# A change to a kernel

A Trainium2 kernel in raw Bass. Each change is traced through the code before it is run; then its result is given, and at the end why.

## The inputs

From the reference program:

~~~python
D_MODEL = 1024
BATCH = 1
SEQ = 512
DEPTH = 1
MIX_A = D_MODEL // 2
MIX_B = D_MODEL - MIX_A
CHUNK = 128
A_GROUPS = 4
A_GROUP_DIM = MIX_A // A_GROUPS
B_HEAD_DIM = 64
B_HEADS = MIX_B // B_HEAD_DIM
LORA_W = 64
LORA_A = 64
LORA_G = 160
RWKV_COLS = 3 * MIX_B + LORA_W + LORA_A + LORA_G
IN_COLS = 2 * MIX_A + RWKV_COLS
FFN_HIDDEN = ((8 * D_MODEL + 3 * 256 - 1) // (3 * 256)) * 256
ALPHA = (2 * DEPTH) ** 0.25
BETA = (8 * DEPTH) ** -0.25
LN_EPS = 1e-5
GN_EPS = 64e-5
D_MIX = D_MODEL
D_NSA = D_MIX // 2
D_CONV = D_MIX - D_NSA
HEAD_DIM = 64
N_HEADS = D_NSA // HEAD_DIM
N_KV = 2
REP = N_HEADS // N_KV
KV_W = N_KV * HEAD_DIM
N_GATES = 3 * N_HEADS
D_IN = D_NSA + 6 * KV_W + N_GATES + 3 * D_CONV
L_CMP = 32
S_CMP = 16
L_SLC = 64
N_SEL = 16
WINDOW = 512
Q_BLOCK = 128
CMP_HIDDEN = 256
CONV_W = 3
D_FF = 2816
N_BUCKETS = 32
MAX_DIST = 128
RMS_EPS = 1e-6
NEG = -1e30
FORCE_BONUS = 1e4
_drawn_inputs = setup_inputs
def setup_inputs(seed=0):
    out = dict(first_inputs(seed))
    for name, value in second_inputs(seed + 1).items():
        if name != "x":
            out[name + "_2"] = value
    return out
def setup_inputs(seed=0):
    import zlib
    import numpy as np
    out = dict(_drawn_inputs(seed))
    spreads = {}
    factors = {'b_ada': 2.867,
     'sg_ln_g': 8.0,
     'sg_ln_b': 38.459,
     'b_s': 4.264,
     'w_up': 7.739,
     'a0': 8.0,
     'k_k': 36.487,
     'k_a': 8.0,
     'lnx_g': 8.0,
     'lnx_b': 40.588,
     'pe_cmp_k_2': 3.769}
    for name, (base, spread) in spreads.items():
        noise = np.random.default_rng([zlib.crc32(name.encode()), seed]).standard_normal(out[name].shape)
        drawn = base * np.exp(spread * noise) if base else spread * noise
        out[name] = jnp.asarray(drawn.astype(out[name].dtype))
    for name, factor in factors.items():
        out[name] = (out[name] * factor).astype(out[name].dtype)
    return out
~~~

## The kernel

This version passes the check below. Parts that the changes do not touch are left out, as marked.

~~~python
import math
import numpy as np
import concourse.bass as bass
from concourse import mybir
F32 = mybir.dt.float32
F32R = mybir.dt.float32r
ACT = mybir.ActivationFunctionType
ALU = mybir.AluOpType
AX_X = mybir.AxisListType.X
P = 128
SEQ = 512
TT = SEQ // P
DM = 1024
KC = DM // P
# ... lines 15 to 17 left out
CH = 32
NCH = P // CH
FFN = 2816
FT = FFN // P
# ... lines 22 to 48 left out
        at, n = CONSTS[name]
# ... lines 50 to 55 left out
    half = (j // 16) == (i // 16)
# ... lines 57 to 73 left out
    win = [("lora0", ((lora, 256),)), ("lora1", ((lora + 160, 128),))]
# ... lines 75 to 91 left out
    for part, name in ((1, "cg"), (2, "xt"), (0, "bg")):
# ... lines 93 to 98 left out
UNITS = weight_units()
UNIT_AT = {u[0]: n for n, u in enumerate(UNITS)}
UNIT_SIZE = [u[3] * sum(w for _, w in u[4]) for u in UNITS]
UNIT_START = [sum(UNIT_SIZE[:n]) for n in range(len(UNITS) + 1)]
SPLIT_UNITS = [n for n, u in enumerate(UNITS) if u[1] != "w_ada"]
# ... lines 104 to 110 stand in the diff
    def done(self, ins, sem=None):
        sem = self.own if sem is None else sem
        self.count[sem.name] = self.count.get(sem.name, 0) + 1
        ins.then_inc(sem, 1)
        self.last = (sem, self.count[sem.name])
    def settle(self):
        self.eng.wait_ge(*self.last)
    def step(self, ins, sem=None):
        self.done(ins, sem)
        self.settle()
class Banks:
    def __init__(self):
        self.fills = [0] * 8
        self.drains = {"dve": [0] * 8, "act": [0] * 8}
        self.of = {}
        self.turn = 0
        self.shared = range(4, 8)
    def add(self, name, bank=None, dve=0, act=0, unit=None):
# ... lines 129 to 131 left out
        before = {e: self.drains[e][bank] for e in self.drains}
# ... lines 133 to 136 left out
        after = {e: self.drains[e][bank] for e in self.drains}
        self.of[name] = (bank, self.fills[bank] if unit is None else SPLIT_AT[UNIT_AT[unit]] + 1, before, after,
                         unit is not None)
def plan_banks():
    b = Banks()
    turn = [0]
    def dense(name, drains):
        pair = 2 * (turn[0] % 2)
        turn[0] += 1
        for j, drain in enumerate(drains):
            b.add((name, j), pair + j, unit=name if j == len(drains) - 1 else None, **drain)
    def dense_rows(name, last_unit, act=0):
# ... lines 149 to 156 left out
        dense(name, drains=[dict(dve=1, act=1)] * (1 if name == "lora1" else 2))
        if name == "lora0":
            b.add("bias", act=1)
        for step in EARLY.get(name, ()):
            plan_prep(b, *step)
    for name in ("pv0", "pv1", "pu0", "pu1"):
        dense(name, drains=[dict(act=1)] * 2)
        for step in EARLY.get(name, ()):
            plan_prep(b, *step)
    b.shared = range(8)
    for kind, *args in CHUNK_SCHEDULE:
# ... lines 168 to 184 left out
            for h in range(2):
                b.add(("y", args[0], h), dve=1)
# ... lines 187 to 199 stand in the diff
                            ("bonus", 13, dict(dve=1)), ("g", 13, dict(act=1))):
        if at == part:
# ... lines 202 to 248 left out
        for n, (stage, q) in enumerate(STAGE_ORDER):
# ... lines 250 to 260 left out
    for n, step in enumerate(chain):
# ... lines 262 to 267 left out
    for part in range(7):
        order += [("norm", 2, part), ("norm", 3, part)]
        if part in (1, 2, 3, 4, 5):
# ... lines 271 to 280 left out
FIRST_UNITS = ("cmp", "q0", "q1", "slc", "win", "gates")
# ... lines 282 to 284 left out
    return [(st, slot - lag) for st, lag in (("scores", 0), ("turn2", 2), ("values", 3))
            if 0 <= slot - lag < len(ITEMS)]
# ... lines 287 to 295 stand in the diff
            kv = "k" if name == "q1" else "v"
            if name == "win":
                b.add(("turn_v", "slc"), act=1)
# ... lines 299 to 302 left out
    for n, name in enumerate(SLOT_UNITS):
        dense(name, drains=[dict(act=1) if name[:2] == "cg" else dict(dve=1)] * 2)
# ... lines 305 to 307 left out
                b.add((st, item), **(dict(act=1) if by_act else dict(dve=1)))
# ... lines 309 to 316 stand in the diff
def build(nc, src, out):
# ... lines 318 to 321 left out
    def place(name, shape, dt=F32, at=None):
        size = (4 * int(np.prod(shape[1:])) + 31) // 32 * 32
        if at is None:
            at = byte["at"]
            byte["at"] += size
        t = nc.alloc_sbuf_tensor_at(name, list(shape), dt, offset=at)
        return t, at + size
# ... lines 329 to 333 left out
    act_at = byte["at"]
    slots_at = act_at - 2 * SPLIT * 8192
    act_hi, _ = place("act_hi", [P, KC, SEQ], F32R)
    act_lo, _ = place("act_lo", [P, KC, SEQ], F32R)
    xres, _ = place("xres", [P, TT, DM])
    acc, _ = place("acc", [P, 2 * DM])
    pc, _ = place("params", [P, N_COLS])
    omu, _ = place("one_minus_mu", [P, N_MU])
    oka, _ = place("one_minus_ka", [P, 4])
    affine, _ = place("affine", [P, 4, KC])
    modc, _ = place("mod_columns", [P, 2 * KC])
    ident, _ = place("ident", [P, P])
    bd64, _ = place("bd64", [P, P])
    stats, _ = place("stats", [P, 2, 6])
    mv, _ = place("mean_var", [P, TT, 2])
    rstd, _ = place("rstd", [P, TT])
    ones, _ = place("ones", [P, 1])
    bias4, _ = place("bias4", [4, SEQ])
# ... lines 352 to 387 left out
    h_temp, _ = place("h_temp", [P, 2, SEQ], F32, pair_at + 12288)
    rps = [operands[q]["ar"][:, 0, :] for q in range(2)]
    squares_y, turned_y = ([operands[q][n] for q in range(2)] for n in ("kt", "bt"))
    row_a, _ = place("row_a", [P, DM], F32, pair_at)
    row_b, _ = place("row_b", [P, DM], F32, pair_at + 4096)
# ... lines 393 to 396 left out
    relb, _ = place("relb", [P, N_HEADS], F32, z)
# ... lines 398 to 421 left out
    hid_hi, e1 = place("hid_hi", [P, FT, SEQ], F32R, arena)
    hid_lo, e1 = place("hid_lo", [P, FT, SEQ], F32R, e1)
    assert e1 <= nc.sbuf_usable_end, (e1, nc.sbuf_usable_end)
    nxt = arena
    xn2, _ = place("xn2", [P, TT, DM], F32, nxt)
# ... lines 427 to 433 left out
    gate = here("gate", [P, TT, 24])
# ... lines 435 to 456 left out
    row3, z = place("row3", [P, DM], F32, arena + 4 * TT * DM)
    rms_t, z = place("rms_t", [P, DM], F32, z)
    rms_t3, _ = place("rms_t3", [P, DM], F32, z)
    row4, z = place("row4", [P, DM], F32, act_at)
    rms_t2, z = place("rms_t2", [P, DM], F32, z)
    rms_t4, _ = place("rms_t4", [P, DM], F32, z)
    squares, z = place("squares", [P, 2 * TT], F32, byte["small"])
    x_sums, _ = place("x_sums", [P, TT], F32, z)
# ... lines 465 to 467 left out
    drained = {"dve": [sem(f"dve_drained{i}") for i in range(8)],
               "act": [sem(f"act_drained{i}") for i in range(8)]}
    raw_landed = [sem(f"raw_landed{i}") for i in range(RAW)]
    hi_ready, lo_ready, unit_used, ada_used = sem("hi_ready"), sem("lo_ready"), sem("unit_used"), sem("ada_used")
    act_step, dve_step, pool_step = sem("act_step"), sem("dve_step"), sem("pool_step")
    load = {n: sem(f"load_{n}") for n in ("x", "params", "consts", "masks", "gmlp", "rows0", "rows1", "rows2",
                                          "bias", "out", "rel", "tabs", "w1", "strip0", "strip", "rows3", "rows4")}
    S = {n: sem(n) for n in ("silu_c", "future_ready", "ada_used_pe", "ada_scaled", "xn_ready", "affine1", "h_hi", "h_lo", "shift_ready", "lora_ready",
                             "kk_raw", "kk_sq", "cs_ready", "exp_ready", "minus_ready", "r_ready", "ep_ready", "rows_free", "root_ready", "inverse_ready", "norm_root", "prep_ready",
                             "operands_ready", "u_ready", "wst_ready", "pv_ready", "pv_std", "pv_root", "gelu_ready",
                             "r0_ready", "zero_ready", "y_centred", "y_sq", "y_var", "y_norm", "yb_ready",
                             "y_hi", "y_lo", "y_lo_last", "gates_ready", "var1", "root1", "xn2_ready", "affine2", "hid_hi_ready",
                             "hid_ready", "var2", "root2", "x_ready", "x_ready_last", "x_ready2", "offset_ready", "normal_ready", "ss3", "root3", "xn3_ready", "xn3_first", "grow_ready", "strip_ready", "blk_ready", "hc_ready", "low_ready",
                             "zeroed", "cmp_scaled", "exp_done", "gate_ready", "o_ready", "upper_free", "y2_hi", "y2_lo", "squares_ready",
                             "rms_ready", "rms_root", "x_rms_ready", "x_rms_root", "x_inverse", "conv1_ready", "gelu2", "prod2", "hid2_hi", "hid2_lo", "out_ready", "keys_part", "weight_ready")}
    def job(name):
        return bank_of[name]
    def bank(name):
        return banks[job(name)[0]]
    def claim(pe, name):
        b, _, before, _, _ = job(name)
        for e in ("dve", "act"):
            if before[e]:
                pe.wait_ge(drained[e][b], before[e])
    def full_sem(name):
        b, n, _, _, by_unit = job(name)
        return (unit_used if by_unit else filled[b]), n
    def await_full(eng, name):
        eng.wait_ge(*full_sem(name))
# ... lines 497 to 502 stand in the diff
    def drain(name, by):
        return drained[by][job(name)[0]]
    def raw_ready(eng, n):
        eng.wait_ge(raw_landed[n % RAW], 16 * (n // RAW + 1))
    def col(name, j=0):
        return pc[:, COLS[name] + j:COLS[name] + j + 1]
# ... lines 509 to 514 left out
    def head_of(h):
        return slice(h * HD, (h + 1) * HD)
    def piece(t, c):
        return slice(t * P + c * CH, t * P + (c + 1) * CH)
# ... lines 519 to 534 stand in the diff
            a.done(act.activation(values[:].rearrange("p t d -> p (t d)"), bank(("turn_v", name))[:], ACT.Copy),
                   drain(("turn_v", name), "act"))
        def compress(kv):
            j = "kv".index(kv)
# ... lines 539 to 588 left out
        for n, name in enumerate(SLOT_UNITS):
            convert()
            for slot in slots_of(n):
# ... lines 592 to 599 left out
                if 0 <= slot < len(ITEMS):
# ... lines 601 to 604 left out
                    else:
                        a.step(act.activation(scores[x][:, 0:w], scores[x][:, 0:w], ACT.Exp, bias=low[:, x:x + 1],
                                              scale=-1.0, accum_out=den[:, x:x + 1]), S["exp_done"])
# ... lines 608 to 621 left out
        for k in range(PAIRS):
            await_full(act, ("turn_o", k))
            a.done(act.activation(act_hi[:, k, :], bank(("turn_o", k))[:], ACT.Copy), drain(("turn_o", k), "act"))
        act.dma_start(row3[:], src["mix_post"].partition_broadcast(P)).then_inc(load["rows3"], 16)
        def squares_of_rows(stage, e, t, temp):
            if t < TT:
                for j in range(2):
                    await_full(act, (stage, t, j))
                    a.step(act.activation(temp[:, 0:SEQ], bank((stage, t, j))[:], ACT.Square,
                                          accum_out=squares[:, 2 * t + j:2 * t + j + 1]), drain((stage, t, j), "act"))
            if t > 0 and t <= TT:
                act.wait_ge(S["rms_ready"], TT * e + t)
# ... lines 634 to 650 stand in the diff
            name = f"up2_{m}"
            pair = [acc[:, SEQ * (2 * (m % 2) + j):SEQ * (2 * (m % 2) + j) + SEQ] for j in range(2)]
# ... lines 653 to 660 left out
        for n in range(FT // 2):
            convert()
            if n == 0:
                await_full(act, (f"up2_{FT - 1}", 1))
# ... lines 665 to 674 stand in the diff
            if j:
                await_full(dve, ("hidden", "k"))
            for g in range(N_KV):
                rows = slice(HD * g, HD * g + HD)
# ... lines 679 to 781 left out
        for k in range(PAIRS):
            await_full(dve, ("turn_o", k))
            await_drained(dve, ("turn_o", k), "act")
            tt(act_lo[:, k, :], bank(("turn_o", k))[:], act_hi[:, k, :].bitcast(F32), ALU.subtract, sem=drain(("turn_o", k), "dve"))
        def mean_square(stage, t):
            for j in range(2):
                await_drained(dve, (stage, t, j), "act")
            tt(rstd[:, t:t + 1], squares[:, 2 * t:2 * t + 1], squares[:, 2 * t + 1:2 * t + 2], ALU.add)
            ts(rstd[:, t:t + 1], rstd[:, t:t + 1], 1.0 / DM, RMS_EPS, ALU.mult, ALU.add, sem=S["rms_ready"])
        def add_rms(stage, e, t, row, temp, sem):
            dve.wait_ge(S["rms_root"], TT * e + t + 1)
            d.step(V.reciprocal(rstd[:, t:t + 1], rstd[:, t:t + 1]))
            for j in range(2):
                h = slice(SEQ * j, SEQ * j + SEQ)
                stt(temp[:, h], bank((stage, t, j))[:], rstd[:, t:t + 1], row[:, h], ALU.mult, ALU.mult,
# ... lines 797 to 812 stand in the diff
            for j in range(2):
# ... lines 814 to 820 left out
            tt(pair[1], pair[1], pair[0], ALU.mult, sem=S["prod2"])
            dve.wait_ge(S["hid2_hi"], m + 1)
            tt(hid_lo[:, m, :], pair[1], hid_hi[:, m, :].bitcast(F32), ALU.subtract, sem=S["hid2_lo"])
        dve.wait_ge(load["rows4"], 16)
        for s in range(TT + 1):
            if s < TT:
# ... lines 827 to 834 stand in the diff
            pe.wait_ge(load["tabs"], 32)
            pe.wait_ge(S["blk_ready"], 8 * (j + 1))
            claim(pe, ("hidden", kv))
# ... lines 838 to 855 left out
        def gates_features():
            (hi, lo), w = next_unit("gates")
            claim(pe, ("gates", 0))
            for k in range(KC):
                mm = three(bank(("gates", 0))[0:24, :], (hi[:, k, :], lo[:, k, :]), (act_hi[:, k, :], act_lo[:, k, :]),
                           k == 0, k == KC - 1)
            mm.then_inc(full_sem(("gates", 0))[0], 1)
        def turn_v(name):
            last = 1 if name != "gates" else 0
            await_drained(pe, (name, last), "act")
            claim(pe, ("turn_v", name))
            n = 24 if name == "gates" else P
# ... lines 868 to 880 stand in the diff
                compress("k" if name == "q1" else "v")
        turn_v("win")
        turn_v("gates")
# ... lines 884 to 924 left out
        for k in range(PAIRS):
            claim(pe, ("turn_o", k))
            await_drained(pe, ("values", len(ITEMS) - 1), "dve")
            for t in range(TT):
                mm = pe.transpose(bank(("turn_o", k))[:, tok(t)], o[:, t, P * k:P * k + P], ident[:])
            fill(("turn_o", k), mm)
# ... lines 931 to 939 stand in the diff
    W_IN1 = ("lora0", "lora1", "k0", "k1", "r0", "r1", "v0", "v1", "pv0", "pv1", "pu0", "pu1")
    CHUNK_TILES = ((0, 1), (2, 3))
    def finish(sp):
        for t in range(TT):
            sp.wait_ge(S["out_ready"], t + 1)
            sp.dma_start(out[0, tok(t), :], xres[:, t, :]).then_inc(load["out"], 16)
        sp.wait_ge(load["out"], 16 * TT)
    @block.sync
    def _(sp):
        sp.dma_start(pc[:], src["params"]).then_inc(load["params"], 16)
        at, n = CONSTS["ident"]
        sp.dma_start(ident[:], const("ident")).then_inc(load["consts"], 16)
# ... lines 952 to 973 left out
        def times(out, x, y, sem=None):
# ... lines 975 to 1002 left out
    def _(pool):
        o = Order(pool, pool_step)
        def split(units):
            for n in units:
                i, size = SPLIT_AT[n], UNIT_SIZE[n]
                pool.wait_ge(hi_ready, i + 1)
                pool.tensor_tensor(wlo[i % SPLIT][:, :size], raw[n % RAW][:, :size], whi[i % SPLIT][:, :size],
                                   ALU.subtract).then_inc(lo_ready, 1)
# ... lines 1011 to 1023 left out
        for kind, *args in CHUNK_SCHEDULE:
# ... lines 1025 to 1038 left out
            elif kind == "mixer" and args[0] < 2:
                part, at, n = ((uT, 0, 4), (vT, 4, 2))[args[0]]
                pool.wait_ge(S["y_hi"], args[0] + 1)
                o.step(pool.tensor_tensor(act_lo[:, at:at + n, :], part[:, 0:n, :], act_hi[:, at:at + n, :].bitcast(F32),
                                          ALU.subtract), S["y_lo"])
                if args[0] == 0:
# ... lines 1045 to 1056 stand in the diff
        at = [0]
        def convert():
            i = at[0]
            at[0] += 1
            if i == len(SPLIT_UNITS):
                return
            n = SPLIT_UNITS[i]
            raw_ready(act, n)
            if i >= SPLIT:
                act.wait_ge(unit_used, i - SPLIT + 1)
            a.done(act.activation(whi[i % SPLIT][:, :UNIT_SIZE[n]], raw[n % RAW][:, :UNIT_SIZE[n]], ACT.Copy),
                   hi_ready)
        act.wait_ge(load["params"], 16)
        a.done(act.activation(pc[:, COLS["c"]:COLS["c"] + KC], pc[:, COLS["c"]:COLS["c"] + KC], ACT.Silu), S["silu_c"])
# ... lines 1071 to 1077 stand in the diff
        def affine_hi(stage, part):
            if isinstance(part, str):
# ... lines 1080 to 1084 left out
            act.wait_ge(S["affine1"], part // 2 + 1)
            for k in range(KC):
                await_full(act, (stage, k))
                a.done(act.activation(act_hi[:, k, :], bank((stage, k))[:], ACT.Identity,
                                      bias=affine[:, part + 1, k:k + 1], scale=affine[:, part, k:k + 1]),
# ... lines 1090 to 1244 left out
        for kind, *args in CHUNK_SCHEDULE:
# ... lines 1246 to 1255 left out
            elif kind == "mod_rows":
                await_full(act, ("mod_rows", *args))
                a.done(act.activation(acc[:, SEQ * args[0]:SEQ * args[0] + SEQ], bank(("mod_rows", *args))[:], ACT.Copy),
# ... lines 1259 to 1277 stand in the diff
            name = f"up1_{m}"
            await_full(act, (name, 0))
            a.done(act.activation(acc[:, 0:SEQ], bank((name, 0))[:], ACT.Silu), drain((name, 0), "act"))
            await_drained(act, (name, 1), "dve")
# ... lines 1282 to 1323 stand in the diff
        V = dve
        counts = {"ada": 0}
        def ts(out, in0, s1, s2=None, op0=ALU.mult, op1=None, sem=None):
            d.step(V.tensor_scalar(out, in0, s1, s2, op0, op1) if op1 is not None else
                   V.tensor_scalar(out, in0, s1, None, op0), sem)
        def tt(out, a, b, op, sem=None):
            d.step(V.tensor_tensor(out, a, b, op), sem)
        def stt(out, a, s, b, op0, op1, sem=None):
            d.step(V.scalar_tensor_tensor(out=out, in0=a, scalar=s, in1=b, op0=op0, op1=op1), sem)
# ... lines 1333 to 1346 left out
        def offset(t):
            stt(mv[:, t, 0:1], mv[:, t, 0:1], -1.0, rstd[:, t:t + 1], ALU.mult, ALU.mult, sem=S["offset_ready"])
        def normalise():
            ts(rstd[:], mv[:, :, 1], LN_EPS, op0=ALU.add, sem=S["var1"])
            dve.wait_ge(S["root1"], 1)
            d.step(V.reciprocal(rstd[:], rstd[:]))
            for t in range(TT):
                offset(t)
        def affine_row(t, g, b, sem=None):
# ... lines 1356 to 1368 left out
                tt(act_lo[:, k, :], full, act_hi[:, k, :].bitcast(F32), ALU.subtract, sem=S["h_lo"])
        def mod_columns(sums, part, g, b, sh, sc, sem=None):
# ... lines 1371 to 1374 left out
            tt(affine[:, part + 1, :], affine[:, part + 1, :], modc[:, 0:KC], ALU.add, sem=S["affine1"])
# ... lines 1376 to 1395 left out
        def shifted(name, j, dest, mu, sem=None):
# ... lines 1397 to 1461 left out
        def add(name, o, x, y):
            d.done(V.tensor_tensor(o, x, y, ALU.add), drain(name, "dve"))
# ... lines 1464 to 1542 left out
        for kind, *args in CHUNK_SCHEDULE:
# ... lines 1544 to 1561 left out
            elif kind == "mixer" and args[0] >= 2:
                n = args[0]
                dve.wait_ge(S["y_hi"], n + 1)
                tt(act_lo[:, 4 + n, :], vT[:, n, :], act_hi[:, 4 + n, :].bitcast(F32), ALU.subtract, sem=S["y_lo_last"])
        def residual(stage, t, gate, temp):
            for j in range(2):
                h = slice(SEQ * j, SEQ * j + SEQ)
                await_full(dve, (stage, t, j))
                tt(temp[:, h], bank((stage, t, j))[:], gate[:, h], ALU.mult, sem=drain((stage, t, j), "dve"))
            stt(xres[:, t, :], xres[:, t, :], ALPHA, temp[:], ALU.mult, ALU.add)
            layer_stats(t, xres[:, t, :])
            ts(rstd[:, t:t + 1], mv[:, t, 1:2], LN_EPS, op0=ALU.add, sem=S["var1"])
        def inverse(n, t):
# ... lines 1575 to 1596 stand in the diff
            await_drained(dve, (name, 0), "act")
            tt(acc[:, SEQ:2 * SEQ], bank((name, 1))[:], acc[:, 0:SEQ], ALU.mult, sem=drain((name, 1), "dve"))
            dve.wait_ge(S["hid_hi_ready"], m + 1)
            tt(hid_lo[:, m, :], acc[:, SEQ:2 * SEQ], hid_hi[:, m, :].bitcast(F32), ALU.subtract, sem=S["hid_ready"])
            if m < TT:
# ... lines 1602 to 1625 stand in the diff
        def three(o, l, r, first, last):
            pe.matmul(o, l[0], r[0], start=first, stop=False)
            pe.matmul(o, l[0], r[1], start=False, stop=False)
            return pe.matmul(o, l[1], r[0], start=False, stop=last)
        def next_unit(name):
            i = used[0]
            used[0] += 1
            n = SPLIT_UNITS[i]
            assert UNITS[n][0] == name, (UNITS[n][0], name)
            pe.wait_ge(lo_ready, i + 1)
            kc = UNITS[n][3]
            w = UNIT_SIZE[n] // kc
            return [x[i % SPLIT][:, :kc * w].rearrange("p (k n) -> p k n", k=kc) for x in (whi, wlo)], w
        def dense_feature(name, blocks, beside=None, stage=None, upper_first=False):
            (hi, lo), w = next_unit(name)
            def product(j, k, step=None):
                step = k if step is None else step
                c = slice(P * j, P * j + P)
                return three(bank((name, j))[:], (hi[:, k, c], lo[:, k, c]), (act_hi[:, k, :], act_lo[:, k, :]),
                             step == 0, step == KC - 1)
            if stage is not None:
# ... lines 1647 to 1656 stand in the diff
                            mm.then_inc(full_sem((name, j))[0], 1)
# ... lines 1658 to 1670 left out
        def dense_token(name, per_bank):
            (hi, lo), w = next_unit(name)
            for j in range(TT // per_bank):
# ... lines 1674 to 1679 left out
                mm.then_inc(full_sem((name, j))[0], 1)
        def rows_product(stage, n, n_units, weights, parts, t, k, turned=False):
            (hi, lo), (hi_in, lo_in) = weights, parts
            for j in range(2):
                c, f = slice(SEQ * j, SEQ * j + SEQ), 2 * ((n + 2) % 4 if turned else n) + k
                last = n == n_units - 1 and k == 1
                mm = three(bank((stage, t, j))[:], (hi_in[:, f, tok(t)], lo_in[:, f, tok(t)]),
                           (hi[:, k, c], lo[:, k, c]), n == k == 0, last)
                if last:
# ... lines 1689 to 1695 stand in the diff
                if n == n_units - 1:
                    order = [(t, k) for t in range(TT) for k in range(2)]
                elif n == 0 or early:
                    tiles = (TT - 1,) if early else range(TT)
                    order = [(t, k) for k in range(2) for t in tiles]
                if ready is not None and n in ready:
                    pe.wait_ge(*ready[n])
                for t, k in order:
                    if n == k == 0:
                        for j in range(2):
                            claim(pe, (stage, t, j))
# ... lines 1707 to 1712 stand in the diff
            mm.then_inc(filled[job(name)[0]], 1)
        def turn_x(stage, ready, source=xres, features=range(KC), tiles=range(TT)):
            for k in features:
                claim(pe, (stage, k))
            for n, t in enumerate(tiles):
                pe.wait_ge(ready[0], ready[1] + n + 1)
                for k in features:
                    mm = pe.transpose(bank((stage, k))[:, tok(t)], source[:, t, P * k:P * k + P], ident[:])
                    if n == TT - 1:
                        mm.then_inc(filled[job((stage, k))[0]], 1)
# ... lines 1723 to 1735 left out
        def fill(name, mm):
            mm.then_inc(filled[job(name)[0]], 1)
# ... lines 1738 to 1786 left out
            def product(o, l, r, start=True, stop=True):
                return pe.matmul(o, l, r, start=start, stop=stop)
# ... lines 1789 to 1957 left out
        for kind, *args in CHUNK_SCHEDULE:
# ... lines 1959 to 1975 left out
                mod_rows(*args)
# ... lines 1977 to 1988 stand in the diff
    c = lambda v: np.asarray(v).reshape(-1, P).T
# ... lines 1990 to 2005 left out
    parts = []
    for _, matrix, row, tiles, ranges in UNITS:
# ... lines 2008 to 2034 left out
~~~

## The check

Each version is built for the chip and then run in the instruction-level simulator with its race detector on. The run must end, and the outputs must be finite and agree with the reference within bounds. A version can fail by a data race, a semaphore race, a deadlock, NaN or inf, wrong values, a read of memory that it has not written, or a refusal by the build. The simulator fills memory that was never written with NaN and refuses most reads of bytes that still belong to an earlier tile.

## Change 1, to the kernel above

~~~diff
--- before.py
+++ after.py
@@ -104,7 +104,7 @@
 SPLIT_AT = {n: i for i, n in enumerate(SPLIT_UNITS)}
 ADA_PE = (1, 4)
 RAW, SPLIT = 3, 2
-TILE_ORDER = ((0, 1, 3, 2), (0, 1, 2, 3))
+HALF = SEQ // 2
 class Order:
     def __init__(self, eng, own):
         self.eng, self.own, self.count, self.last = eng, own, {}, None
@@ -187,13 +187,18 @@
         elif kind == "norm" and args[1] == 6:
             b.add(("yt", args[0]), act=1)
     b.shared = range(4, 8)
+    def turned_halves(stage, **drains):
+        pair = 2 * (turn[0] % 2)
+        for i, bank in enumerate((pair, pair + 1, 2 - pair, 3 - pair)):
+            b.add((stage, 0, i), bank, **drains)
+        for i in range(KC // 2):
+            b.add((stage, 1, i), KC // 2 + i, **drains)
     dense_rows("mix1", "out1_3")
-    for k in range(KC):
-        b.add(("h2", k), k, dve=1, act=1)
+    turned_halves("h2", dve=2, act=2)
     for m in range(FT):
         dense(f"up1_{m}", drains=[dict(act=1), dict(dve=1)])
     dense_rows("ff1", f"down1_{FT // 2 - 1}")
-    plan_second(b, dense, dense_rows)
+    plan_second(b, dense, dense_rows, turned_halves)
     return b.of
 def plan_prep(b, p, part):
     for name, at, drain in (("z", 0, dict(act=1)), ("a", 0, dict(act=1)), ("kk", 6, dict(dve=1)),
@@ -287,9 +292,8 @@
 def n_keys(item):
     br, _, i = ITEMS[item]
     return (P // S_CMP) * i + P // S_CMP - 1 if br == "cmp" else P * (i + 1)
-def plan_second(b, dense, dense_rows):
-    for k in range(KC):
-        b.add(("h3", k), k, dve=1, act=1)
+def plan_second(b, dense, dense_rows, turned_halves):
+    turned_halves("h3", dve=2, act=2)
     for name in FIRST_UNITS:
         dense(name, drains=[dict(act=1)] * (1 if name == "gates" else 2))
         if name in ("q1", "win"):
@@ -309,8 +313,7 @@
     for k in range(PAIRS):
         b.add(("turn_o", k), act=1, dve=1)
     dense_rows("mix2", "out2_3", act=1)
-    for k in range(KC):
-        b.add(("h4", k), k, dve=1, act=1)
+    turned_halves("h4", dve=2, act=2)
     for m in range(FT):
         dense(f"up2_{m}", drains=[dict(act=1, dve=1)] * 2)
     dense_rows("ff2", f"down2_{FT // 2 - 1}", act=1)
@@ -497,6 +500,11 @@
     def await_drained(eng, name, by):
         b, _, _, after, _ = job(name)
         eng.wait_ge(drained[by][b], after[by])
+    def await_part(eng, name, by, n):
+        b, _, before, _, _ = job(name)
+        eng.wait_ge(drained[by][b], before[by] + n)
+    def half_of(x, k):
+        return x[:, HALF * (k % 2):HALF * (k % 2) + HALF]
     def drained_at(name, by):
         b, _, _, after, _ = job(name)
         return drained[by][b], after[by]
@@ -519,16 +527,15 @@
     def const(name):
         at, n = CONSTS[name]
         return src["consts"][:, at:at + n]
-    row2_a, a2 = place("row2_a", [P, DM], F32, act_at)
+    row2_a, a2 = place("row2_a", [P, DM], F32, e1 - FT * SEQ * 4)
     row2_b, a2 = place("row2_b", [P, DM], F32, a2)
     mixed2, a2 = place("mixed2", [P, DM], F32, a2)
     mixed, _ = place("mixed", [P, DM], F32, arena)
-    def second_act(act, a, convert, affine_hi, square_x, root_x, scaled_x):
+    def second_act(act, a, convert, affine_half, square_x, root_x, scaled_x):
         act.wait_ge(load["strip0"], 16)
         act.dma_start(strip[:], bass.AP(scratch.tensor, P - 1, [[GRID - 1, P], [P * GRID, N_HEADS], [1, SEQ]])).then_inc(load["strip"], 16)
         act.dma_start(w2k[:], src["w2k"]).then_inc(load["tabs"], 16)
         act.dma_start(w2v[:], src["w2v"]).then_inc(load["tabs"], 16)
-        affine_hi("h3", "nmp")
         act.dma_start(w1[:], src["w1"][0]).then_inc(load["w1"], 16)
         def turned(name, values):
             await_full(act, ("turn_v", name))
@@ -634,17 +641,31 @@
                 a.done(act.activation(rstd[:, t - 1:t], rstd[:, t - 1:t], ACT.Sqrt), S["rms_root"])
         for n in range(3):
             convert()
-        for s in range(TT + 4):
-            squares_of_rows("mix2", 0, s, rms_t)
-            if 0 <= s - 2 < TT:
-                square_x(1, s - 2)
-            if 0 <= s - 3 < TT:
-                root_x(1, s - 3)
-            if 0 <= s - 4 < TT:
-                scaled_x(1, s - 4)
-            if s in (1, TT):
+        def squares_of_tile(t):
+            for j in range(2):
+                await_full(act, ("mix2", t, j))
+                a.step(act.activation(rms_t[:, 0:SEQ], bank(("mix2", t, j))[:], ACT.Square,
+                                      accum_out=squares[:, 2 * t + j:2 * t + j + 1]), drain(("mix2", t, j), "act"))
+        def root_of_tile(t):
+            act.wait_ge(S["rms_ready"], t + 1)
+            a.done(act.activation(rstd[:, t:t + 1], rstd[:, t:t + 1], ACT.Sqrt), S["rms_root"])
+        for half in range(2):
+            t, u = 2 * half, 2 * half + 1
+            squares_of_tile(t)
+            root_of_tile(t)
+            squares_of_tile(u)
+            square_x(1, t)
+            root_of_tile(u)
+            root_x(1, t)
+            if half == 0:
                 convert()
-        affine_hi("h4", "nfp")
+            scaled_x(1, t)
+            square_x(1, u)
+            root_x(1, u)
+            scaled_x(1, u)
+            affine_half("h4", half, "nfp")
+            if half == 0:
+                convert()
         for m in range(FT):
             if m:
                 convert()
@@ -665,10 +686,8 @@
                 act.dma_start(row4[:], src["ffn_post"].partition_broadcast(P)).then_inc(load["rows4"], 16)
         for s in range(TT + 1):
             squares_of_rows("ff2", 1, s, rms_t2)
-    def second_dve(dve, d, ts, tt, stt, affine_lo, x_mean_square, inverse_x):
+    def second_dve(dve, d, ts, tt, stt, affine_lo_half, x_mean_square, inverse_x):
         V = dve
-        temp4 = acc[:].rearrange("p (a n) -> p a n", a=4)
-        affine_lo("h3", "nmp", temp4)
         def windows(kv):
             j = "kv".index(kv)
             pe_at = COLS["pe_" + kv]
@@ -797,16 +816,17 @@
                     sem=drain((stage, t, j), "dve"))
             tt(xres[:, t, :], xres[:, t, :], temp[:], ALU.add, sem)
         dve.wait_ge(load["rows3"], 16)
-        for s in range(TT + 4):
-            if s < TT:
-                mean_square("mix2", s)
-            if 0 <= s - 1 < TT:
-                add_rms("mix2", 0, s - 1, row3, rms_t3, S["x_ready2"])
-            if 0 <= s - 2 < TT:
-                x_mean_square(1, s - 2)
-            if 0 <= s - 3 < TT:
-                inverse_x(1, s - 3)
-        affine_lo("h4", "nfp", temp4)
+        for half in range(2):
+            t, u = 2 * half, 2 * half + 1
+            mean_square("mix2", t)
+            add_rms("mix2", 0, t, row3, rms_t3, S["x_ready2"])
+            mean_square("mix2", u)
+            x_mean_square(1, t)
+            add_rms("mix2", 0, u, row3, rms_t3, S["x_ready2"])
+            inverse_x(1, t)
+            x_mean_square(1, u)
+            inverse_x(1, u)
+            affine_lo_half("h4", half, "nfp")
         for m in range(FT):
             name = f"up2_{m}"
             pair = [acc[:, SEQ * (2 * (m % 2) + j):SEQ * (2 * (m % 2) + j) + SEQ] for j in range(2)]
@@ -827,8 +847,7 @@
                 mean_square("ff2", s)
             if s:
                 add_rms("ff2", 1, s - 1, row4, rms_t4, S["out_ready"])
-    def second_pe(pe, three, next_unit, dense_feature, dense_token, dense_rows, turn_x, fill):
-        turn_x("h3", (S["xn3_first"], 0), xn2, tiles=TILE_ORDER[0])
+    def second_pe(pe, three, next_unit, dense_feature, dense_token, dense_rows, dense_halves, fill):
         def compress(kv):
             j = "kv".index(kv)
             pe.wait_ge(load["w1"], 16 * (j + 1))
@@ -868,13 +887,12 @@
             for t in range(TT):
                 mm = pe.transpose(bank(("turn_v", name))[:, n * t:n * t + n], before_turn[name][0:n, tok(t)], ident[0:n, 0:n])
             fill(("turn_v", name), mm)
-        for name in FIRST_UNITS:
-            if name in ("slc", "win"):
+        dense_halves(FIRST_UNITS[:2], "h3", xn2, (S["xn3_first"], 0))
+        for n, name in enumerate(FIRST_UNITS):
+            if name == "gates":
+                gates_features()
+            elif n >= 2:
                 dense_feature(name, 2)
-            elif name == "gates":
-                gates_features()
-            else:
-                dense_feature(name, 2, stage="h3" if name == FIRST_UNITS[0] else None)
             if name == "win":
                 turn_v("slc")
             if name in ("q1", "win"):
@@ -931,9 +949,9 @@
         dense_rows("mix2", "out2", 4, (act_hi, act_lo),
                    ready={0: (S["y2_lo"], 2), 1: (S["y2_lo"], 4), 2: drained_at(("turn_o", 1), "dve"),
                           3: drained_at(("turn_o", 3), "dve")}, turned=True)
-        turn_x("h4", (S["xn3_ready"], 0), xn2)
-        for m in range(FT):
-            dense_feature(f"up2_{m}", 2, stage=None if m else "h4")
+        dense_halves(("up2_0", "up2_1"), "h4", xn2, (S["xn3_ready"], 0))
+        for m in range(2, FT):
+            dense_feature(f"up2_{m}", 2)
         dense_rows("ff2", "down2", FT // 2, (hid_hi, hid_lo),
                    ready={n: (S["hid2_lo"], 2 * n + 2) for n in range(FT // 2)})
     block = ctx.enter_context(nc.Block())
@@ -1045,12 +1063,14 @@
                     split(SPLIT_UNITS[len(W_IN1):len(W_IN1) + 2])
         split(SPLIT_UNITS[len(W_IN1) + 2:SPLIT_AT[UNIT_AT["cmp"]]])
         second = SPLIT_AT[UNIT_AT["cmp"]]
-        for t in range(TT - 1):
-            pool.wait_ge(load["rows2"], 32)
-            pool.wait_ge(S["normal_ready"], t + 1)
+        pool.wait_ge(load["rows2"], 32)
+        for n, t in enumerate((0, 2)):
+            pool.wait_ge(S["normal_ready"], n + 1)
             o.step(pool.tensor_tensor(xres[:, t, :], xres[:, t, :], row2_a[:], ALU.mult))
             o.step(pool.tensor_tensor(xres[:, t, :], xres[:, t, :], row2_b[:], ALU.add), S["x_ready"])
-        split(SPLIT_UNITS[second:])
+            if n == 0:
+                split(SPLIT_UNITS[second:second + 2])
+        split(SPLIT_UNITS[second + 2:])
     @block.scalar
     def _(act):
         a = Order(act, act_step)
@@ -1071,7 +1091,7 @@
         act.wait_ge(S["var1"], 1)
         a.done(act.activation(rstd[:], rstd[:], ACT.Sqrt), S["root1"])
         def normalise(n, t, sem):
-            act.wait_ge(S["offset_ready"], TT * n + t + 1)
+            act.wait_ge(S["offset_ready"], TT * n + (t if n < 2 else t // 2) + 1)
             a.done(act.activation(xres[:, t, :], xres[:, t, :], ACT.Identity, bias=mv[:, t, 0:1], scale=rstd[:, t:t + 1]), sem)
         for t in range(TT):
             normalise(0, t, S["xn_ready"])
@@ -1259,19 +1279,33 @@
                        drain(("mod_rows", *args), "act"))
         act.dma_start(row_a[:], src["ln1_g"].partition_broadcast(P)).then_inc(load["rows1"], 16)
         act.dma_start(row_b[:], src["ln1_b"].partition_broadcast(P)).then_inc(load["rows1"], 16)
-        for n in range(3):
+        for n in range(2):
             convert()
+        def affine_half(stage, half, part):
+            for k in range(KC):
+                name = (stage, half, k // 2)
+                await_full(act, name)
+                to, of = act_hi[:, k, HALF * half:HALF * half + HALF], half_of(bank(name), k)
+                if isinstance(part, str):
+                    ins = act.activation(to, of, ACT.Copy, scale=col(part, k))
+                else:
+                    ins = act.activation(to, of, ACT.Identity, bias=affine[:, part + 1, k:k + 1], scale=affine[:, part, k:k + 1])
+                a.done(ins, drain(name, "act"))
         def root_of_variance(n):
             t = (n - 1) % TT
             act.wait_ge(S["var1"], n + 1)
             a.done(act.activation(rstd[:, t:t + 1], rstd[:, t:t + 1], ACT.Sqrt), S["root1"])
-        for s in range(TT + 1):
-            if s < TT:
-                root_of_variance(1 + s)
-            if s:
-                normalise(1, s - 1, S["xn_ready"])
-        convert()
-        affine_hi("h2", 2)
+        act.wait_ge(S["affine1"], 2)
+        for half in range(2):
+            root_of_variance(1 + 2 * half)
+            root_of_variance(2 + 2 * half)
+            normalise(1, 2 * half, S["xn_ready"])
+            if half == 0:
+                convert()
+            normalise(1, 2 * half + 1, S["xn_ready"])
+            affine_half("h2", half, 2)
+            if half == 0:
+                convert()
         def ffn_first(m):
             if m:
                 convert()
@@ -1282,42 +1316,43 @@
             a.done(act.activation(hid_hi[:, m, :], acc[:, SEQ:2 * SEQ], ACT.Copy), S["hid_hi_ready"])
         for m in range(FT):
             ffn_first(m)
-        for n in range(FT // 2):
+        for n in range(FT // 2 - 1):
             convert()
-            if n == 0:
-                await_full(act, (f"up1_{FT - 1}", 1))
+            if n == 2:
+                act.wait_ge(unit_used, SPLIT_AT[UNIT_AT["down1_2"]] + 1)
                 act.dma_start(row2_a[:], src["ln2_g"].partition_broadcast(P)).then_inc(load["rows2"], 16)
                 act.dma_start(row2_b[:], src["ln2_b"].partition_broadcast(P)).then_inc(load["rows2"], 16)
         def square_x(e, t):
             if e:
                 act.wait_ge(S["x_ready2"], t + 1)
-            elif t < TT - 1:
-                act.wait_ge(S["x_ready"], t + 1)
+            elif t % 2 == 0:
+                act.wait_ge(S["x_ready"], t // 2 + 1)
             else:
-                act.wait_ge(S["x_ready_last"], 1)
+                act.wait_ge(S["x_ready_last"], t // 2 + 1)
             a.done(act.activation(xn2[:, t, :], xres[:, t, :], ACT.Square, accum_out=x_sums[:, t:t + 1]),
                    S["squares_ready"])
         def root_x(e, t):
-            act.wait_ge(S["x_rms_ready"], TT * e + TILE_ORDER[e].index(t) + 1)
+            act.wait_ge(S["x_rms_ready"], TT * e + t + 1)
             a.done(act.activation(x_sums[:, t:t + 1], x_sums[:, t:t + 1], ACT.Sqrt), S["x_rms_root"])
         def scaled_x(e, t):
             act.wait_ge(S["x_inverse"], t + 1)
             a.done(act.activation(xn2[:, t, :], xres[:, t, :], ACT.Copy, scale=x_sums[:, t:t + 1]), S["xn3_ready"])
-        for t in range(TT - 1):
-            root_of_variance(1 + TT + t)
-            if t:
-                normalise(2, t - 1, S["normal_ready"])
-        normalise(2, TT - 2, S["normal_ready"])
-        square_x(0, 0)
-        root_of_variance(1 + TT + TT - 1)
-        for t in TILE_ORDER[0][1:]:
-            square_x(0, t)
-            if t == 1:
-                root_x(0, 0)
-            root_x(0, t)
-            if t == 3:
+        for half in range(2):
+            first = 2 * half
+            root_of_variance(1 + TT + first)
+            if half:
+                normalise(2, first, S["normal_ready"])
                 convert()
-        second_act(act, a, convert, affine_hi, square_x, root_x, scaled_x)
+                root_of_variance(2 + TT + first)
+            else:
+                root_of_variance(2 + TT + first)
+                normalise(2, first, S["normal_ready"])
+                convert()
+            for t in (first, first + 1):
+                square_x(0, t)
+                root_x(0, t)
+            affine_half("h3", half, "nmp")
+        second_act(act, a, convert, affine_half, square_x, root_x, scaled_x)
     @block.vector
     def _(dve):
         d = Order(dve, dve_step)
@@ -1575,22 +1610,36 @@
             dve.wait_ge(S["root1"], n + 1)
             d.step(V.reciprocal(rstd[:, t:t + 1], rstd[:, t:t + 1]))
         def x_mean_square(e, t):
-            dve.wait_ge(S["squares_ready"], TT * e + TILE_ORDER[e].index(t) + 1)
+            dve.wait_ge(S["squares_ready"], TT * e + t + 1)
             ts(x_sums[:, t:t + 1], x_sums[:, t:t + 1], 1.0 / DM, RMS_EPS, ALU.mult, ALU.add, sem=S["x_rms_ready"])
         def inverse_x(e, t):
-            dve.wait_ge(S["x_rms_root"], TT * e + TILE_ORDER[e].index(t) + 1)
+            dve.wait_ge(S["x_rms_root"], TT * e + t + 1)
             d.step(V.reciprocal(x_sums[:, t:t + 1], x_sums[:, t:t + 1]), S["x_inverse"] if e else None)
             if not e:
                 ts(xn2[:, t, :], xres[:, t, :], x_sums[:, t:t + 1], sem=S["xn3_first"])
+        def affine_lo_half(stage, half, part, temp=None):
+            for k in range(KC):
+                name, to = (stage, half, k // 2), slice(HALF * half, HALF * half + HALF)
+                await_drained(dve, name, "act")
+                of, hi, lo = half_of(bank(name), k), act_hi[:, k, to].bitcast(F32), act_lo[:, k, to]
+                if isinstance(part, str):
+                    stt(lo, of, col(part, k), hi, ALU.mult, ALU.subtract, sem=drain(name, "dve"))
+                    continue
+                full = temp[:, k % 2, 0:HALF]
+                ts(full, of, affine[:, part, k:k + 1], affine[:, part + 1, k:k + 1], ALU.mult, ALU.add, sem=drain(name, "dve"))
+                tt(lo, full, hi, ALU.subtract, sem=S["h_lo"])
         await_drained(dve, ("mod_rows", 3), "act")
-        for s in range(TT + 1):
-            if s < TT:
-                residual("mix1", s, acc[:, 0:DM], mixed)
-            if s:
-                t = s - 1
-                inverse(1 + t, t)
-                offset(t)
-        affine_lo("h2", 2, h_temp)
+        for half in range(2):
+            t, u = 2 * half, 2 * half + 1
+            if half == 0:
+                residual("mix1", t, acc[:, 0:DM], mixed)
+            residual("mix1", u, acc[:, 0:DM], mixed)
+            for x in (t, u):
+                inverse(1 + x, x)
+                offset(x)
+            if half == 0:
+                residual("mix1", 2, acc[:, 0:DM], mixed)
+            affine_lo_half("h2", half, 2, h_temp)
         for m in range(FT):
             name = f"up1_{m}"
             await_full(dve, (name, 1))
@@ -1602,24 +1651,29 @@
                 dve.wait_ge(load["rows1"], 32)
                 affine_row(m, row_a, row_b)
         dve.wait_ge(load["rows2"], 32)
-        gate, last = acc[:, DM:2 * DM], TT - 1
-        for t in range(last):
-            residual("ff1", t, gate, mixed2)
-            for n in ((), (0,), (1, 2))[t]:
-                inverse(1 + TT + n, n)
-                offset(n)
-        residual("ff1", last, gate, mixed2)
-        stt(xres[:, last, :], xres[:, last, :], mv[:, last, 0:1], row2_a[:], ALU.subtract, ALU.mult)
-        inverse(1 + TT + last, last)
-        stt(xres[:, last, :], xres[:, last, :], rstd[:, last:last + 1], row2_b[:], ALU.mult, ALU.add, sem=S["x_ready_last"])
-        x_mean_square(0, 0)
-        x_mean_square(0, 1)
-        inverse_x(0, 0)
-        inverse_x(0, 1)
-        for t in TILE_ORDER[0][2:]:
-            x_mean_square(0, t)
-            inverse_x(0, t)
-        second_dve(dve, d, ts, tt, stt, affine_lo, x_mean_square, inverse_x)
+        gate = acc[:, DM:2 * DM]
+        def second_norm(t):
+            stt(xres[:, t, :], xres[:, t, :], mv[:, t, 0:1], row2_a[:], ALU.subtract, ALU.mult)
+            inverse(1 + TT + t, t)
+            stt(xres[:, t, :], xres[:, t, :], rstd[:, t:t + 1], row2_b[:], ALU.mult, ALU.add, sem=S["x_ready_last"])
+        residual("ff1", 0, gate, mixed2)
+        for half in range(2):
+            t, u = 2 * half, 2 * half + 1
+            residual("ff1", u, gate, mixed2)
+            if half == 0:
+                inverse(1 + TT + t, t)
+                offset(t)
+            second_norm(u)
+            for x in (t, u):
+                x_mean_square(0, x)
+                inverse_x(0, x)
+            if half == 0:
+                residual("ff1", 2, gate, mixed2)
+            affine_lo_half("h3", half, "nmp")
+            if half == 0:
+                inverse(1 + TT + 2, 2)
+                offset(2)
+        second_dve(dve, d, ts, tt, stt, affine_lo_half, x_mean_square, inverse_x)
     @block.tensor
     def _(pe):
         used = [0]
@@ -1647,10 +1701,7 @@
                 for j in range(blocks):
                     claim(pe, (name, j))
                 for k in range(KC):
-                    if stage in ("h1", "h2"):
-                        pe.wait_ge(S["h_lo"], KC * (int(stage[1]) - 1) + k + 1)
-                    else:
-                        await_drained(pe, (stage, k), "dve")
+                    pe.wait_ge(S["h_lo"], k + 1)
                     for j in range(blocks):
                         mm = product(j, k)
                         if k == KC - 1:
@@ -1689,7 +1740,8 @@
                     mm.then_inc(full_sem((stage, t, j))[0], 1)
             return mm
         def dense_rows(stage, unit, n_units, parts, begun=None, ready=None, turned=False):
-            for n in range(n_units):
+            halves = stage != "ff2"
+            for n in range(n_units - 2 if halves else n_units):
                 early = begun is not None and n < len(begun)
                 weights = begun[n] if early else next_unit(f"{unit}_{n}")[0]
                 order = [(t, k) for k in range(2) for t in range(TT)]
@@ -1707,6 +1759,59 @@
                     mm = rows_product(stage, n, n_units, weights, parts, t, k, turned)
                 if n < n_units - 1:
                     mm.then_inc(unit_used, 1)
+            if not halves:
+                return
+            last_two = {}
+            for n, tiles in ((n_units - 2, (0, 1, 2)), (n_units - 1, (0, 1)), (n_units - 2, (3,)), (n_units - 1, (2, 3))):
+                if n not in last_two:
+                    last_two[n] = next_unit(f"{unit}_{n}")[0]
+                    if ready is not None and n in ready:
+                        pe.wait_ge(*ready[n])
+                for t in tiles:
+                    for k in range(2):
+                        mm = rows_product(stage, n, n_units, last_two[n], parts, t, k, turned)
+                if tiles == (3,):
+                    mm.then_inc(unit_used, 1)
+        def turn_half(stage, half, source, ready):
+            for i in range(KC // 2):
+                claim(pe, (stage, half, i))
+            for t in range(2):
+                pe.wait_ge(ready[0], ready[1] + 2 * half + t + 1)
+            for i in range(KC // 2):
+                for k in (2 * i, 2 * i + 1):
+                    for t in range(2):
+                        at = HALF * (k % 2) + P * t
+                        mm = pe.transpose(bank((stage, half, i))[:, at:at + P], source[:, 2 * half + t, P * k:P * k + P], ident[:])
+                fill((stage, half, i), mm)
+        def dense_halves(names, stage, source, ready):
+            weights = []
+            for half in range(2):
+                turn_half(stage, half, source, ready)
+                to = slice(HALF * half, HALF * half + HALF)
+                for u, name in enumerate(names):
+                    if half == 0:
+                        weights.append(next_unit(name)[0])
+                        for j in range(2):
+                            claim(pe, (name, j))
+                    hi, lo = weights[u]
+                    def product(j, k):
+                        c = slice(P * j, P * j + P)
+                        mm = three(bank((name, j))[:, to], (hi[:, k, c], lo[:, k, c]), (act_hi[:, k, to], act_lo[:, k, to]),
+                                   k == 0, k == KC - 1)
+                        if half and k == KC - 1:
+                            mm.then_inc(full_sem((name, j))[0], 1)
+                    if u:
+                        for j in range(2):
+                            for k in range(KC):
+                                product(j, k)
+                        continue
+                    for k in range(KC):
+                        if stage == "h2":
+                            pe.wait_ge(S["h_lo"], KC * (half + 1) + k + 1)
+                        else:
+                            await_part(pe, (stage, half, k // 2), "dve", k % 2 + 1)
+                        for j in range(2):
+                            product(j, k)
         def columns(name):
             for j in range(2 * KC):
                 mm = pe.matmul(bank(name)[:, j:j + 1], acc[:, P * j:P * j + P], ones[:], start=False, stop=j == 2 * KC - 1)
@@ -1977,12 +2082,12 @@
             elif kind == "out1":
                 out1(*args)
         dense_rows("mix1", "out1", 4, (act_hi, act_lo), begun, {2: (S["y_lo"], 2), 3: (S["y_lo_last"], 2)})
-        turn_x("h2", (S["xn_ready"], TT))
-        for m in range(FT):
-            dense_feature(f"up1_{m}", 2, stage=None if m else "h2")
+        dense_halves(("up1_0", "up1_1"), "h2", xres, (S["xn_ready"], TT))
+        for m in range(2, FT):
+            dense_feature(f"up1_{m}", 2)
         dense_rows("ff1", "down1", FT // 2, (hid_hi, hid_lo),
                    ready={n: (S["hid_ready"], 2 * n + 2) for n in range(FT // 2)})
-        second_pe(pe, three, next_unit, dense_feature, dense_token, dense_rows, turn_x, fill)
+        second_pe(pe, three, next_unit, dense_feature, dense_token, dense_rows, dense_halves, fill)
     ctx.close()
 def lay_out(inputs):
     x = {k: np.asarray(v) for k, v in inputs.items()}
~~~

### Trace

1. The hunks in order.
 - `TILE_ORDER` becomes `HALF` = 256.
 - `turned_halves` plans four banks in 0..3 and four in 4..7, with `dve=2, act=2`, for h2, h3 and h4.
 - `await_part` and `half_of` are new.
 - `row2_a`, `row2_b` and `mixed2` move from `act_at` to `e1 - FT*SEQ*4`.
 - The ACT and DVE loops of mix2 and h4 go by halves.
 - The PE calls `dense_halves` on pairs of units.
 - Pool handles tiles 0 and 2, with two splits between them.
 - ACT and DVE loops for mix1/h2 and ff1/h3 are rewritten: `var1`, `root1`, `offset_ready`, `x_ready`, `x_ready_last`, `squares_ready`.
 - `dense_rows` interleaves its last two units, except for ff2.

2. Banks. With `pair`=0, half 0 takes 0,1,2,3; with `pair`=2, it takes 2,3,0,1. The next two `dense` calls take `pair`, then the other pair, so `("up1_0", j)` claims the banks of groups i=0,1 and `up1_1` those of i=2,3. Their `before` counts include two drains per engine. `affine_half` and `affine_lo_half` each visit two k per bank, so two increments arrive. Could the ACT and DVE reads of a bank collide? `await_drained(dve, name, "act")` needs both ACT reads, so no.

3. PSUM flags. In `product`, half 0 starts on columns 0..255, and all eight k finish there before half 1 starts on columns 256..511 of the same bank. The Trainium skill's PSUM page states that `first_mm` clears bits over the whole bank, not data. Half 0 adds nothing afterwards, so its sums survive. The transposes into one bank do not accumulate. Only half 1 at k=7 increments, once per bank: `filled` for the first block and `unit_used` for the last, matching one planned fill.

4. `h_lo`. h1 gives 8; half 0 of h2 gives 9..16 and half 1 17..24. `KC * (half + 1) + k + 1` yields 9..16, then 17..24. For h3/h4, `before["dve"] + k % 2 + 1` is +1, then +2 in each bank. These agree.

5. Converts. Old tally: 3+1, 21, 11, 1, later 3+2. New: 2+2, 21, 10, 2, later 3+2. Both segments hold (37 and 5). An extra call would pass the `i == len` guard, but none exists. By the tail, the loop at m=1 converts unit 2 of its FFN, so units 0 and 1 are converted before it: `out1_2`, `out1_3`, `up1_0`, `up1_1` at h2.

6. Two units held at once. Does `dense_rows` starve? For ff1 it holds `down1_9` and `down1_10`; the latter's convert needs only `down1_8` used. The `(3,)` entry increments `unit_used` for `down1_9`; the `last` of tile 3, j=1 then does so for `down1_10`. ACT's next convert (cmp) waits for `down1_9`, and that PE work needs no drain from ACT. For mix1, up1_0 waits for `out1_2` in the same manner; for mix2, up2_0 waits for `out2_2`.

7. mix1/h2. `var1` goes 2,3,4,5 for tiles 0..3; `root_of_variance` waits n+1 = 2,3,4,5. DVE runs residuals 0,1, inverses and offsets 0,1, residual 2, then the half. ACT runs roots 1,2, normalise 0 (`offset_ready` 5), convert, normalise 1 (6). PE needs `xn_ready` 5,6, transposes, ACT drains, DVE drains. Half 1 uses var1 4,5 and offsets 7,8. No cycle. `affine_row(0)` rewrites xres only after up1_0 is full, after every transpose.

8. ff1/h3. `var1` 6..9; ACT roots n=5,6,7,8 wait exactly these. `offset_ready` 9 and 10 match `8 + t//2 + 1` for t=0,2. Half 0: normalise 0, Pool writes xres, `x_ready` 1; DVE `second_norm(1)` gives `x_ready_last` 1; the squares, roots and inverses alternate tile 0, tile 1 on both engines. Is q0 needed too early? PE stops at `next_unit("q0")` inside half 0. ACT converts q0 after `normalise(2, 2)`, which needs offset(2), after DVE's half 0 of h3. That depends on PE's transposes only, issued before q0. The convert needs `down1_10` used, already done. Pool waits for q0's `hi_ready` before `normal_ready` 2; ACT supplies `normal_ready` 2 first and hi next, without waiting on Pool. Closed.

9. mix2/h4. ACT: squares 0, root 0, squares 1, square_x 0, root 1, root_x 0. DVE: mean 0, add 0, mean 1, x_mean 0, add 1, inverse 0, x_mean 1. `rms_ready` 1,2; `rms_root` 1,2; `squares_ready` 5,6; `x_rms_root` 5,6; `x_inverse` 1,2. DVE's x_mean 0 needs square_x 0, ahead of root 1; DVE's add 1 needs root 1, whose `rms_ready` 2 came from mean 1 already. Half 1 repeats with +2.

10. Moved rows. hid_lo takes 22*2048 = 45056 bytes, so `row2_a` starts at hid_lo feature 0; rows a, b and mixed2 cover 12288 bytes, features 0..5. down1_n reads features 2n, 2n+1, so units 0..2 are the readers. ACT waits `unit_used` for `down1_2` before the DMAs; DVE and Pool wait `rows2` 32. Could xn2 (16384 bytes, hid_hi features 0..7) be written while PE still works on units 9 and 10? Those read features 18..21. Closed. ACT's strip, w2 and w1 loads now follow h3's both halves, which need xn3_first 4, so row2 reads are past. The SP lines that may load into this area are left out.

11. act_hi and act_lo. Half 0 of h2 writes tokens 0..255 only after transposes that follow every mix1 matmul in PE order. The skill's TensorE page says MATMULs complete in program order. Half 1 writes columns 256..511, and PE's half 0 products read 0..255: disjoint bytes.

12. Operands. `stt` takes one PSUM input, a column scalar and an SBUF input; matmuls stay within one bank. The bank that `dense_rows` gives each tile is in left-out lines: half 0 in banks 0..3 needs tiles 0,1 (or tile 2 at mix1 and ff1) there. Nothing printed contradicts that. `e1` reuse and `temp4` elsewhere are likewise unseen.

13. Weighing. No printed line yields a race, wrong count or cycle. The riskiest new access is the row2 DMA into hid_lo, closed by `act.wait_ge(unit_used, SPLIT_AT[UNIT_AT["down1_2"]] + 1)`. The residual doubt is the unseen bank map (hang) or unseen loads over row2 (race). The forecast is a pass.

Verdict before the run: it passes the check (chance of passing: 77 in 100).

### Result

The version passed the check. It also gave the right result on a Trainium2 chip.

## Why change 1 passed

A near version failed with a data race:

~~~text
PsumBankConflict: PSUM bank conflict (core 0): DVE READ(bank0) and the earlier Activation READ(bank0) both use PSUM bank 0, partitions 0-31, and nothing orders them: the earlier instruction is Activation instruction #207 and engine DVE is only synchronized with Activation instructions through #206.
Prior Instruction I-1196 : ACT Activation wait:S[filled0]>=32 out=[dt.float32r@act_hi_56_set+512:[[4096, 128], [1, 256]]] in=[dt.float32@bank0_set+256:[[512, 128], [1, 256]], dt.float32@affine_63_set+25:[[32, 128], [1, 1]], dt.float32@affine_63_set+17:[[32, 128], [1, 1]], 0] func=ActivationFunctionType.Identity  update:S[act_drained0]++1
[cut]
~~~

From that version to this one:

~~~diff
--- before.py
+++ after.py
@@ -1092,5 +1092,5 @@
         a.done(act.activation(rstd[:], rstd[:], ACT.Sqrt), S["root1"])
         def normalise(n, t, sem):
-            act.wait_ge(S["offset_ready"], TT * n + t + 1)
+            act.wait_ge(S["offset_ready"], TT * n + (t if n < 2 else t // 2) + 1)
             a.done(act.activation(xres[:, t, :], xres[:, t, :], ACT.Identity, bias=mv[:, t, 0:1], scale=rstd[:, t:t + 1]), sem)
         for t in range(TT):
@@ -1621,5 +1621,5 @@
             for k in range(KC):
                 name, to = (stage, half, k // 2), slice(HALF * half, HALF * half + HALF)
-                await_part(dve, name, "act", k % 2 + 1)
+                await_drained(dve, name, "act")
                 of, hi, lo = half_of(bank(name), k), act_hi[:, k, to].bitcast(F32), act_lo[:, k, to]
                 if isinstance(part, str):
~~~

Two columns k share each bank: `half_of(bank(name), k)` gives k=0 the first 256 columns and k=1 the next 256. ACT reads the bank twice, and each read increments `act_drained`, as planned by `turned_halves("h2", dve=2, act=2)`. The place most easily broken is DVE's first read of that bank, since ACT's second read may still be running. `await_drained(dve, name, "act")` waits for the count after both reads, so DVE starts once ACT has finished with the bank.

The near version waited with `await_part(dve, name, "act", k % 2 + 1)`, one ACT read for k=0. Its message pairs a DVE READ(bank0) with Activation #207, DVE being synchronised only through #206. That ACT instruction reads `bank0_set+256` and writes `act_hi_56_set+512`: k=1 of the first half, with scale and bias at affine +17 and +25, so stage h2. Disjoint columns do not help: the message and the Trainium skill's PSUM page both make the unit bank and quadrant, read against read included.

The other differing line concerns counts. Offsets give 4+4, then tile 0 and tile 2 of ff1: 9 and 10. The passing formula waits for 9 and 10; the old one asked 11 for tile 2, a likely hang (not run).

The trace in hindsight. Step 2 decided it, closing ACT against DVE with `await_drained(dve, name, "act")`; step 8 closed the offset counts, 9 and 10. One false statement is in step 8: DVE's first half of h3 "depends on PE's transposes only". It also awaits ACT's drains, and `residual("ff1", 2, gate, mixed2)` precedes it. ACT issues its `affine_half` before `normalise(2, 2)`, so no cycle follows. Step 5's "none exists" is also false: PE needs `up2_1` in half 0 of h4, so it is converted before the second FFN's loops, whose 21 + 11 calls then serve 31 units, and the last call returns at the guard, as it did before the change. Steps 10 and 12 left open the unseen loads over the row2 area and the bank map of `dense_rows`; the simulator pass settles them for the simulator, and the separate chip run gave the right result. Steps 5 and 6 rest on the left-out unit order.

To carry over. When two column halves are packed into one PSUM bank and two engines read them, check that the second engine waits for all of the first engine's reads of that bank, not only the read of its own columns.
